# A change to a kernel

A Trainium2 kernel in raw Bass. Each change is traced through the code before it is run; then its result is given, and at the end why.

## The inputs

From the reference program:

~~~python
D_MODEL = 1024
BATCH = 1
SEQ = 256
DEPTH = 2
DEC_BATCH = 8
DEC_SEQ = 1
PAST_LEN = 1024
PAGE_SIZE = 128
N_META = 16
N_EVEN = (DEPTH + 1) // 2
N_ODD = DEPTH // 2
CHUNK = 128
RET_HEADS = 4
RET_DK = 64
RET_DV = 128
S5_WIDTH = 512
S5_GROUP = 16
S5_GROUPS = S5_WIDTH // S5_GROUP
S5_STATE = 64
RWKV_HEAD = 64
RWKV_WIDTH = 512
RWKV_HEADS = RWKV_WIDTH // RWKV_HEAD
LORA_W = 64
LORA_A = 64
LORA_G = 128
RWKV_PROJ = 3 * RWKV_WIDTH + LORA_W + LORA_A + LORA_G
RWKV_GN_EPS = 64e-5
MLA_HEADS = 8
Q_LORA = 384
KV_LORA = 256
QK_NOPE = 64
QK_ROPE = 32
V_HEAD = 64
MLA_WIDTH = MLA_HEADS * V_HEAD
MLA_SCALE = (QK_NOPE + QK_ROPE) ** -0.5
ROPE_THETA = 10000.0
N_EGROUPS = 4
E_PER_GROUP = 4
N_EXPERTS = N_EGROUPS * E_PER_GROUP
FINE_TOPK = 2
D_EXPERT = 256
DN_ALPHA = (2 * DEPTH) ** 0.25
DN_BETA = (8 * DEPTH) ** -0.25
EVEN_IN = 2 * RET_HEADS * RET_DK + 2 * RET_HEADS * RET_DV + S5_WIDTH
EVEN_OUT = RET_HEADS * RET_DV + S5_WIDTH
ODD_OUT = RWKV_WIDTH + MLA_WIDTH
~~~

The reference program's inputs, by name, type and shape:

~~~text
x_prompt: float32 [1, 256, 1024]
x_sample: float32 [8, 1, 1024]
state_ret: float32 [1, 8, 4, 64, 128]
state_s5_re: float32 [1, 8, 32, 64]
state_s5_im: float32 [1, 8, 32, 64]
state_wkv: float32 [1, 8, 8, 64, 64]
state_shift: float32 [1, 8, 1792]
cache_kv: float32 [80, 1, 128, 256]
cache_krope: float32 [80, 1, 128, 32]
page_table: int32 [8, 8]
meta_tokens: float32 [16, 1024]
ev_w_in: float32 [1, 1024, 2048]
ret_gn_g: float32 [1, 512]
ret_gn_b: float32 [1, 512]
s5_a_re: float32 [1, 32, 64]
s5_a_im: float32 [1, 32, 64]
s5_log_dt: float32 [1, 32]
s5_b_re: float32 [1, 32, 64, 16]
s5_b_im: float32 [1, 32, 64, 16]
s5_c_re: float32 [1, 32, 16, 64]
s5_c_im: float32 [1, 32, 16, 64]
s5_d: float32 [1, 512]
s5_w_glu: float32 [1, 512, 512]
s5_b_glu: float32 [1, 512]
ev_w_out: float32 [1, 1024, 1024]
od_w_in: float32 [1, 1024, 2464]
rwkv_mu: float32 [1, 1792]
rwkv_w0: float32 [1, 512]
rwkv_w2: float32 [1, 64, 512]
rwkv_a0: float32 [1, 512]
rwkv_a2: float32 [1, 64, 512]
rwkv_g2: float32 [1, 128, 512]
rwkv_k_k: float32 [1, 512]
rwkv_k_a: float32 [1, 512]
rwkv_r_k: float32 [1, 8, 64]
rwkv_gn_g: float32 [1, 512]
rwkv_gn_b: float32 [1, 512]
mla_q_norm: float32 [1, 384]
mla_w_qb: float32 [1, 384, 768]
mla_kv_norm: float32 [1, 256]
mla_w_uk: float32 [1, 256, 8, 64]
mla_w_uv: float32 [1, 256, 8, 64]
od_w_out: float32 [1, 1024, 1024]
ln1_g: float32 [2, 1024]
ln1_b: float32 [2, 1024]
ln2_g: float32 [2, 1024]
ln2_b: float32 [2, 1024]
moe_w_coarse: float32 [2, 1024, 4]
moe_b_coarse: float32 [2, 4]
moe_w_fine: float32 [2, 4, 1024, 4]
moe_b_fine: float32 [2, 4, 4]
moe_w_gate: float32 [2, 16, 1024, 256]
moe_w_up: float32 [2, 16, 1024, 256]
moe_w_down: float32 [2, 16, 256, 1024]
~~~

## The kernel

This version passes the check below. Parts that the changes do not touch are left out, as marked.

~~~python
import math
from contextlib import ExitStack
import numpy as np
import concourse.bass as bass
from concourse import mybir
F32 = mybir.dt.float32
I32 = mybir.dt.int32
ALU = mybir.AluOpType
ACT = mybir.ActivationFunctionType
AX = mybir.AxisListType
P = 128
D = 1024
# ... lines 13 to 16 left out
TT = [(0, 128), (128, 128), (256, NT - 256)]
# ... lines 18 to 21 left out
RH, RDK, RDV = 4, 64, 128
# ... lines 23 to 25 left out
NCH = NPR // CL
UCOL = NCH + 2 * NB
HCOL = NCH + NB
# ... lines 29 to 38 left out
NE, DE = 16, 256
NG, EG = 4, 4
CAP = P
# ... lines 42 to 53 left out
NCONST = _o
# ... lines 55 to 97 left out
VECS = [("ret_gn_g", 4), ("ret_gn_b", 4), ("s5_d", 4), ("s5_b_glu", 4), ("rwkv_mu", 14), ("rwkv_w0", 4),
        ("rwkv_a0", 4), ("rwkv_k_k", 4), ("rwkv_k_a", 4), ("rwkv_r_k", 4), ("rwkv_gn_g", 4), ("rwkv_gn_b", 4),
# ... lines 100 to 107 left out
SLOTF = 2048
U0 = 6
EV_ORDER = [6, 7, 0, 1, 2, 3, 4, 5]
S_EV, S_GLU, S_EVO = 0, 8, 9
S_MOE = [13, 78]
# ... lines 113 to 119 stand in the diff
        self.n, self.slot, self.deep = 0, 0, len(banks)
    def claim(self):
        if not (isinstance(self.n, int) and self.n < self.deep):
            self.eng.wait_ge(self.free, self.n - (self.deep - 1))
        return self._next()
    def take(self):
        self.eng.wait_ge(self.full, self.n + 1)
        return self._next()
# ... lines 128 to 131 left out
class Steps:
    def __init__(self, eng, own):
        self.eng, self.own, self.n = eng, own, {}
    def mark(self, ins, sem):
        ins.then_inc(sem, 1)
        self.n[sem.name] = self.n.get(sem.name, 0) + 1
    def do(self, ins, sem=None):
        sem = self.own if sem is None else sem
        self.mark(ins, sem)
        self.eng.wait_ge(sem, self.n[sem.name])
# ... lines 142 to 147 left out
def program(nc, a, outs):
    sems = {}
    with ExitStack() as ctx:
# ... lines 151 to 154 left out
        def ev(name):
            if name not in sems:
                sems[name] = sem(name)
            return sems[name]
        CST = sb("consts", [P, NCONST])
# ... lines 160 to 165 left out
        S = sb("scratch", [P, SCRATCH])
        banks = [ctx.enter_context(nc.psum_tensor(f"bank{i}", [P, 512], F32)) for i in range(8)]
        VB, AB = banks[:4], banks[4:]
        v_full, v_free, a_full, a_free = sem("v_full"), sem("v_free"), sem("a_full"), sem("a_free")
# ... lines 170 to 181 left out
        def part(o, *dims):
            n = int(np.prod(dims))
            assert o + n <= SCRATCH, (o, dims)
            v = S[:, o:o + n]
            if len(dims) == 1:
                return v
            names = "abcd"[:len(dims)]
            return v.rearrange("p (" + " ".join(names) + ") -> p " + " ".join(names), **dict(zip(names[1:], dims[1:])))
# ... lines 190 to 195 left out
        ident = cst("ident")
# ... lines 197 to 212 left out
        HS = part(M_HS, 2, GP, HCOL)
# ... lines 214 to 226 left out
        OT, OSQ, OSD = part(M_R3, 4, NT), part(M_R3 + 1120, 4, NT), part(M_R3 + 2240, 4, NT)
        HROW = part(M_R2 + 2240, 4, P)
        H0R = part(30304, 2, P)
        HF = part(M_BB, 2, NB, GP)
        HFP = part(M_BB + 256, 2, GP)
# ... lines 232 to 242 stand in the diff
        PLACE = part(7316, 3)
        CNT = part(7320, NG)
        XTM = part(10752, 3, D)
        XG = part(13824, KD, CAP)
        YG = part(14848, NG, D)
        XW, XSIL, XHB = part(10752, 3, SLOTF), part(16896, 2, NT), part(17456, 2, NT)
        XCT, XC, XROW = part(18016, NT), part(18300, 3, NE), part(18350, NT)
# ... lines 250 to 259 left out
        const_load = (CST[:, P:NCONST], a["consts"][:, P:NCONST])
# ... lines 261 to 279 left out
        for l in range(2):
# ... lines 281 to 283 left out
            router_loads.append((RB[:, l, 0:4], a["moe_b_coarse"][l:l + 1, :].to_broadcast([P, 4])))
            router_loads.append((RB[:, l, 4:20], a["moe_b_fine"][l:l + 1].rearrange("l g e -> l (g e)").to_broadcast([P, 16])))
# ... lines 286 to 296 left out
        for l in range(2):
            for e in range(NE):
# ... lines 299 to 315 left out
        slot_done = {}
        mark = {}
        def bc(v, shape, at):
            return v.unsqueeze(at).to_broadcast(shape)
# ... lines 320 to 326 left out
        GG, K2, CS, RTF, ATF, KTF, BTF, KLF, BLF, BON = (part(13440 + 1120 * i, 4, NT) for i in range(10))
        YW = CS
# ... lines 329 to 346 left out
        OSQ1, OSD1 = part(25872, 4, NT), part(26992, 4, NT)
        MIXR1, MIXS1 = part(28460, 4, NT), part(29580, 4, NT)
# ... lines 349 to 356 left out
        QLP, QLF, CS8, C8T = resv(0, NB, 3, 64), resv(1536, 3, 64), resv(1728, 288), resv(2016, 3, NB)
# ... lines 358 to 374 left out
        def odd_pe(pe, V, A, close, until, slot, used, to_fm, project, fm_sums, out_and_moe):
# ... lines 376 to 514 left out
            fm_sums(YW, cst("blk"), 4, False, "hn_mean", None)
            fm_sums(MSQ, cst("ones"), 3, True, "qa_var", "qa_sq", A)
            fm_sums(OSQ1, cst("blk"), 4, False, "hn_var1", "hn_sq", A)
# ... lines 518 to 551 left out
            for t, (c0, r) in enumerate(TT):
# ... lines 553 to 557 left out
            for t, (c0, r) in enumerate(TT):
# ... lines 559 to 585 left out
            def sample_scores(sm):
# ... lines 587 to 594 left out
                for half in range(2):
                    until(f"kt{sm}{half}")
                    b = V.claim()
                    for k in range(3):
                        ins = pe.matmul(b[0:64, :], QLP[0:96, sm, k, :], KT3[half][k][0:96, :], start=(k == 0), stop=(k == 2))
                    close(V, ins, "scs")
                    kt_read[sm, half] = (v_full, V.n)
# ... lines 602 to 659 left out
            for t, (c0, r) in enumerate(TT):
# ... lines 661 to 665 left out
        def odd_dve(dve, V, s, until, empty, mul, add, sub, centre, scale, out_and_moe):
            dve.wait_ge(ev("od_in"), 16 * len(od_loads))
            b = V.take()
            for m in range(RT_N):
                until(f"od{m}")
                s.mark(sub(DIF[:, m, 1:NPR], PR[:, m, 0:NPR - 1], PR[:, m, 1:NPR]), dve_step)
                s.mark(dve.tensor_scalar(DIF[:, m, 0:1], PR[:, m, 0:1], -1.0, None, ALU.mult), dve_step)
                ins = sub(DIF[:, m, NPR:NT], b[:, NB * m:NB * m + NB], PR[:, m, NPR:NT])
                s.do(ins, v_free if m == RT_N - 1 else None)
                s.mark(dve.scalar_tensor_tensor(XM[:, m, :], DIF[:, m, :], vec("rwkv_mu", m), PR[:, m, :], ALU.mult, ALU.add), ev("xm_ready"))
            dve.wait_ge(ev("xm_ready"), RT_N)
            for q in range(0, RT_N, 4):
                n = min(4, RT_N - q)
# ... lines 679 to 687 stand in the diff
            for m in range(4):
                ins = dve.tensor_tensor_scan(CS[:, m, 0:NPR], cst("scan"), SW[:, m, 0:NPR], 0.0, ALU.mult, ALU.add)
                s.do(ins, ev("cs_ready") if m == 3 else None)
            s.do(sub(ATF[:, :, 0:NPR], CS[:, :, 0:NPR], SW[:, :, 0:NPR]))
            nf = NPR // WC
            chunks = lambda v: v[:, :, 0:nf * WC].rearrange("p m (c l) -> p m c l", l=WC)
            s.do(sub(chunks(KLF), chunks(CS), chunks(CS)[:, :, :, WC - 1:WC].to_broadcast([P, 4, nf, WC])))
            s.do(sub(KLF[:, :, nf * WC:NPR], CS[:, :, nf * WC:NPR], CS[:, :, NPR - 1:NPR].to_broadcast([P, 4, NPR - nf * WC])), ev("exp_in"))
            until("kk_sq")
            s.do(dve.tensor_scalar(E2, E2, 1e-12, None, ALU.max))
            s.do(dve.reciprocal(E2, E2))
# ... lines 699 to 703 left out
            s.mark(dve.tensor_scalar(SMP[:, 0], KK[:, :, cols], -1.0, None, ALU.mult), dve_step)
# ... lines 705 to 709 left out
            for m in range(4):
                b = V.take()
                s.do(mul(BON[:, m, :], b[:, 0:NT], XV[:, m, :]), v_free)
            pc_ = slice(0, NPR)
            s.do(mul(RTF[:, :, pc_], RTF[:, :, pc_], XR[:, :, pc_]))
            s.do(dve.scalar_tensor_tensor(ATF[:, :, pc_], ATF[:, :, pc_], -1.0, KK[:, :, pc_], ALU.mult, ALU.mult))
# ... lines 716 to 725 left out
            for tt, (c0, r) in enumerate(PT):
# ... lines 727 to 730 left out
                def mk(name):
                    return bc(cst(name)[:r, 0:r], [r, 4, r], 1)
# ... lines 733 to 760 left out
                for c in range(nch):
                    s.do(mul(GTM[:, c], bc(cst("id64"), [P, 4, WD], 1), bc(PL[:, :, 4 * tt + c], [P, 4, WD], 2)))
# ... lines 763 to 773 left out
            s.do(dve.tensor_copy(YW[:, :, NPR:NT], b[:, 0:4 * NB].rearrange("p (m b) -> p m b", m=4)), v_free)
            s.do(mul(MSQ, QA, QA), ev("qa_sq"))
            until("yw")
            centre(YW, OSQ1, WD)
            until("qa_var")
            s.do(mul(MSQ[:, 0:2], CKV, CKV), ev("kv_sq"))
            s.do(dve.reciprocal(MSD[:, 0], MSD[:, 0]))
            for m in range(3):
                s.do(dve.scalar_tensor_tensor(QAN[:, m, :], QA[:, m, :], vec("mla_q_norm", m), MSD[:, 0], ALU.mult, ALU.mult), ev("qan_ready") if m == 2 else None)
            until("kv_var")
# ... lines 784 to 792 stand in the diff
            s.do(add(KRR, RT1, RT2), ev("krr_ready"))
# ... lines 794 to 799 stand in the diff
                s.do(mul(RT2[ro], b[ro, 0:NT], cst("sinr")[ro]))
                s.do(mul(RT1[ro], Q96[ro, h, :], cst("cosr")[ro]))
                s.do(add(Q96[ro, h, :], RT1[ro], RT2[ro]), v_free)
            s.do(dve.tensor_copy(K96[ro], bc(KRR[ro], [32, MH, NT], 1)), ev("k96_rope"))
            for t, (c0, r) in enumerate(TT):
# ... lines 805 to 816 stand in the diff
            for sm in range(NB):
                s.do(dve.tensor_copy(QLP[0:96, sm, :, 8 * sm:8 * sm + 8], QLF[0:96, :, 8 * sm:8 * sm + 8]), ev("qlp_ready") if sm == NB - 1 else None)
            def take_scores(h):
                for t, (c0, r) in enumerate(PT):
                    b = V.take()
                    if c0:
                        s.do(dve.tensor_scalar(SCM[:r, h % 2, t, 0:c0], b[:r, 0:c0], SCALE, None, ALU.mult))
                    s.do(dve.scalar_tensor_tensor(SCM[:r, h % 2, t, c0:c0 + r], b[:r, c0:c0 + r], SCALE, cst("causal")[:r, 0:r], ALU.mult, ALU.add), v_free)
                    s.do(dve.tensor_reduce(STAT[:r, h % 2, t, 0:1], SCM[:r, h % 2, t, 0:c0 + r], AX.X, ALU.max, negate=True), ev("s_ready"))
            take_scores(0)
            for h in range(MH):
                for t, (c0, r) in enumerate(PT):
                    dve.wait_ge(ev("p_exp"), 3 * h + t + 1)
                    st = STAT[:r, h % 2, t, :]
                    s.do(dve.reciprocal(st[:, 2:3], st[:, 1:2]))
                    p = SCM[:r, h % 2, t, 0:c0 + r]
                    s.do(dve.tensor_scalar(p, p, st[:, 2:3], None, ALU.mult), ev("p_ready") if t == 2 else None)
# ... lines 834 to 844 left out
            s.do(dve.tensor_reduce(STS[0:64, 0:1], SCS[0:64, :], AX.X, ALU.max, negate=True))
            s.do(dve.tensor_scalar(STS[0:64, 0:1], STS[0:64, 0:1], SCALE, None, ALU.mult), ev("ss_ready"))
            dve.wait_ge(ev("ps_exp"), 1)
            s.do(dve.reciprocal(STS[0:64, 2:3], STS[0:64, 1:2]))
            s.do(dve.tensor_scalar(SCS[0:64, :], SCS[0:64, :], STS[0:64, 2:3], None, ALU.mult), ev("ps_ready"))
# ... lines 850 to 861 left out
            s.do(dve.tensor_copy(STS[:, 3:4], MIXS1[:, 0, NPR:NPR + 1]), ev("mix_ready"))
            out_and_moe(1)
            for t, (c0, r) in enumerate(TT):
                for h in range(2):
                    empty(YOUT[:r, t, 512 * h:512 * h + 512], 512, r)
        def odd_act(act, A, s, empty, std, moe):
# ... lines 868 to 881 left out
            for m in range(4):
                empty(GG[:, m, :], NT)
# ... lines 884 to 886 left out
            act.activation(ATF[:, :, 0:NPR], ATF[:, :, 0:NPR], ACT.Exp, scale=-DECAY).then_inc(ev("exps"), 1)
            act.activation(KLF[:, :, 0:NPR], KLF[:, :, 0:NPR], ACT.Exp, scale=DECAY).then_inc(ev("exps"), 1)
            act.activation(RTF[:, :, 0:NPR], CS[:, :, 0:NPR], ACT.Exp, scale=-DECAY).then_inc(ev("exps"), 1)
            act.activation(KTF[:, :, 0:NPR], CS[:, :, 0:NPR], ACT.Exp, scale=DECAY).then_inc(ev("exps"), 1)
            act.activation(PL[:, :, 0:8], CS[:, :, WC - 1:8 * WC:WC], ACT.Exp, scale=-DECAY)
            act.activation(PL[:, :, 8], CS[:, :, NPR - 1], ACT.Exp, scale=-DECAY).then_inc(ev("exps"), 1)
            act.activation(SMP[:, 1], SW[:, :, NPR:NT], ACT.Exp, scale=-DECAY).then_inc(ev("exps"), 1)
            for tt, (c0, r) in enumerate(PT):
                b = A.take()
                act.activation(YW[:, :, c0:c0 + r], b[:, 0:4 * r].rearrange("p (h x) -> p h x", h=4), ACT.Copy).then_inc(a_free, 1)
            empty(MSD[:, 0, :], NT, ACT.Sqrt, scale=1.0 / QL, bias=eps[1e-6])
            std(OSD1, WD, 64e-5, 4)
            empty(MSD[:, 1, :], NT, ACT.Sqrt, scale=1.0 / KVL, bias=eps[1e-6])
# ... lines 900 to 909 left out
            for h in range(MH):
# ... lines 911 to 919 left out
                act.activation(MIXS1[o:o + 64, h // 2, 0:NPR], b[o:o + 64, 0:NPR], ACT.Copy).then_inc(a_free, 1)
            act.wait_ge(ev("ss_ready"), 1)
            act.activation(SCS[0:64, :], SCS[0:64, :], ACT.Exp, bias=STS[0:64, 0:1], scale=SCALE, accum_out=STS[0:64, 1:2]).then_inc(ev("ps_exp"), 1)
            moe(1)
        def odd_pool(pool, s):
            def sum_start(l):
                pool.wait_ge(ev("ln_done"), KD * (2 * l + 1))
                pool.tensor_scalar(RES[:, :, :], XT[:, :, :], ALPHA, None, ALU.mult).then_inc(ev("sum_start"), 1)
# ... lines 928 to 949 left out
            q_ = [bc(SV5[:, q, :], sh, 1) for q in range(5)]
            for half in range(2):
                hs = slice(16 * half, 16 * half + 16)
                st, tt = WKS[:, hs, :], pool.tensor_tensor
                s.do(tt(TS, st, q_[0], ALU.mult))
                row_sums(SAS[:, hs])
                s.do(tt(st, st, q_[1], ALU.mult))
                s.do(tt(TS, bc(SAS[:, hs], sh, 2), q_[2], ALU.mult))
                s.do(tt(st, st, TS, ALU.add))
                s.do(tt(TS, bc(SVV[:, hs], sh, 2), q_[3], ALU.mult))
                s.do(tt(st, st, TS, ALU.add), ev("wks_ready"))
                s.do(tt(TS, st, q_[4], ALU.mult))
# ... lines 962 to 966 left out
            pool.wait_ge(ev("wkv_out"), 16 * 2)
# ... lines 968 to 973 left out
        def odd_sp(sp, store, fill, over_capacity_sp):
# ... lines 975 to 980 left out
            store(outs[9][0].rearrange("b h (two i) j -> (b h two) i j", two=2), WKS, "wkv_out")
            sp.wait_ge(*mark["swo"])
            store(outs[8][0, 0].rearrange("h i j -> i h j"), SWO[0:WD], "wkv_out")
# ... lines 984 to 993 left out
            sp.wait_ge(ev("wkv_out"), 16 * 2)
# ... lines 995 to 1000 left out
            for n in range(S_ODO + 3, S_MOE[1] + 3 * NE):
# ... lines 1002 to 1009 left out
        def _(pe):
            V, A = Ring(pe, VB, v_full, v_free), Ring(pe, AB, a_full, a_free)
            def close(ring, ins, name=None):
                ins.then_inc(ring.full, 1)
                if name:
                    mark[name] = (ring.free, ring.n)
            def until(name):
                pe.wait_ge(*mark[name])
            def slot(n):
                pe.wait_ge(w_in[n % NSLOT], landed(n))
            def used(n, ring):
                slot_done[n] = (ring.full, ring.n)
            def to_fm(src, name, r_of=TT, tiles=4):
# ... lines 1023 to 1026 left out
                    close(V, ins, name)
            def project(n, m2, width, src, kt, ring, name, cols=None):
                b = ring.claim()
                w = SLOT_view(SLOT, n, kt, width)
                for k in range(kt):
                    ins = pe.matmul(b[:, 0:NT], w[:, k, P * m2:P * m2 + P], src[:, k, :], start=(k == 0), stop=(k == kt - 1))
# ... lines 1033 to 1039 stand in the diff
            pe.wait_ge(ev("s5_in"), 16 * len(s5_loads))
            b = V.claim()
            for j in range(2):
                for t in range(2):
                    ins = pe.transpose(b[:, P * (2 * j + t):P * (2 * j + t) + P], CN[:, j, t, :], ident)
            close(V, ins, "c_turned")
            until("x_fm")
            for j in range(8):
                if j == 2:
                    until("proj1")
                    for t, (c0, r) in enumerate(TT):
# ... lines 1051 to 1056 left out
                    for j2 in range(4):
                        ins = pe.transpose(b[:, GP * j2:GP * j2 + GP], ROWS[0:GP, 11 + j2, :], ident[:GP, :GP])
                    close(V, ins, "s5_vecs")
                slot(S_EV + j)
                for m2 in range(2):
                    project(S_EV + j, m2, 256, XT, KD, A, f"proj{j}")
                used(S_EV + j, A)
            until("proj3")
            for m in range(4):
                b = V.claim()
                close(V, pe.matmul(b[:, 0:NT], cst("perm64"), QK[:, m, :], start=True, stop=True), f"rope{m}")
            pe.wait_ge(ev("bi_ready"), 1)
            for j in range(2):
                for g in range(0, GP, 4):
                    b = A.claim()
                    for i in range(4):
# ... lines 1073 to 1095 left out
            close(V, ins, "h0")
# ... lines 1097 to 1135 left out
            for t, (c0, r) in enumerate(TT):
# ... lines 1137 to 1141 left out
            for t, (c0, r) in enumerate(TT):
# ... lines 1143 to 1185 left out
            def ln_sums(c, free0):
                b = V.claim()
                for m in range(KD):
                    pe.wait_ge(v_free, free0 + m + 1)
# ... lines 1190 to 1200 left out
            def over_capacity_pe(l):
                pe.wait_ge(ev("over_known"), l + 1)
                over = pe.value_load(OVER[0:1, l:l + 1], min_val=0, max_val=1)
                with pe.If(over > 0):
                    until(f"moe_out{l}")
                    pe.wait_ge(ev(f"x_comb{l}"), 1)
                    for t, (c0, r) in enumerate(TT):
                        ins = pe.transpose(banks[7][0:NE, c0:c0 + r], XC[:r, t, :], ident[:r, :r])
                    ins.then_inc(ev(f"x_full{l}"), 1)
                    pe.wait_ge(ev(f"x_comb{l}"), 2)
                    with pe.Fori(0, NE) as e:
# ... lines 1212 to 1218 left out
                        pe.matmul(banks[6][:, 0:NT], cst("ones")[0:NE, :], XROW[0:NE, :], start=True, stop=True).then_inc(ev(f"x_full{l}"), 1)
# ... lines 1220 to 1225 left out
                    pe.wait_ge(ev(f"x_dve{l}"), 2 * NE + 2)
            def out_and_moe(l, s_out):
                mixr, mixs = ((MIXR, MIXS), (MIXR1, MIXS1))[l]
                pe.wait_ge(ev("mix_ready"), 2 * (l + 1))
# ... lines 1230 to 1243 left out
                for t, (c0, r) in enumerate(TT):
# ... lines 1245 to 1248 left out
                for t, (c0, r) in enumerate(TT):
# ... lines 1250 to 1256 left out
                one = lambda t: RT[:TT[t][1], 0, t, 0:NG]
                for t, (c0, r) in enumerate(TT):
                    for u in range(t):
                        pe.matmul(b[:, NG * t:NG * t + NG], cst("ones"), one(u), start=(u == 0), stop=False)
                    pe.matmul(b[:, NG * t:NG * t + NG], cst("before")[:r, :], one(t), start=(t == 0), stop=True)
                for t, (c0, r) in enumerate(TT):
# ... lines 1263 to 1266 left out
                def pack(g):
                    for kh in range(4):
                        b = V.claim()
                        for k2 in range(2):
                            k = 2 * kh + k2
                            for t, (c0, r) in enumerate(TT):
                                sel = DSP[:r, t, g, :] if isinstance(g, int) else DSP[:r, t, bass.ds(g, 1), :].rearrange("p a c -> p (a c)")
                                ins = pe.matmul(b[:, CAP * k2:CAP * k2 + CAP], XTM[:r, t, P * k:P * k + P], sel, start=(t == 0), stop=(t == 2))
                        close(V, ins)
                pack(0)
                for g in range(NG):
                    b = A.claim()
# ... lines 1279 to 1301 stand in the diff
                def gate_up(e, i):
                    wait_fill(e, 0, i)
                    wait_fill(e, 1, i)
                    n = s0 + 3 * e
                    for ring, w in ((A, SLOT_view(SLOT, n, KD, DE)), (V, SLOT_view(SLOT, n + 1, KD, DE))):
                        b = ring.claim()
                        for f in range(2):
# ... lines 1309 to 1343 stand in the diff
                    b = V.claim()
                    for g in range(NG):
                        ins = pe.matmul(b[:, 0:NT], YG[:, g, P * m:P * m + P], DSPT[:, g, :], start=(g == 0), stop=(g == NG - 1))
                    close(V, ins, f"moe_out{l}")
                over_capacity_pe(l)
# ... lines 1349 to 1352 left out
        def _(dve):
            V = Ring(dve, VB, v_full, v_free)
            s = Steps(dve, dve_step)
            def until(name):
                dve.wait_ge(*mark[name])
            def empty(dst, width=None, rows=P):
                b = V.take()
                src = b[:rows, 0:width or int(np.prod(dst.shape[1:]))]
                s.do(dve.tensor_copy(dst, src if len(dst.shape) == 2 else src.rearrange("p (a b) -> p a b", a=dst.shape[1])), v_free)
            def mul(o, x, y):
                return dve.tensor_tensor(o, x, y, ALU.mult)
            def add(o, x, y):
                return dve.tensor_tensor(o, x, y, ALU.add)
# ... lines 1366 to 1376 left out
            dt = bc(row[2][:, 4:6], [GP, 2, SP_N], 2)
# ... lines 1378 to 1381 left out
            s.do(dve.tensor_scalar(t2, t1, 1.0 / (2 * math.pi), None, ALU.mult))
# ... lines 1383 to 1385 left out
            for c in (c1, c2, 2 * math.pi - c1 - c2):
                s.do(dve.scalar_tensor_tensor(t1, t2, -c, t1, ALU.mult, ALU.add))
            PI = 3.1415925
            s.do(dve.tensor_scalar(t2, t1, math.pi / 2, None, ALU.add))
            s.do(dve.tensor_scalar(t3, t2, PI, -2 * math.pi, ALU.is_gt, ALU.mult))
# ... lines 1391 to 1399 left out
            s.do(dve.reciprocal(t4, t0))
# ... lines 1401 to 1409 left out
            for t, (c0, r) in enumerate(TT):
# ... lines 1411 to 1417 left out
            def cmul(ore, oim, xr, xi, yr, yi, last=None, q1=q1, q2=q2):
# ... lines 1419 to 1430 left out
                s.do(add(oim, w1, w2), last)
            for lo, n in ((1, 1), (1, 2), (1, 4)):
                step = [bc(PW[:, j, n, :], [P, n, GP], 1) for j in range(2)]
                cmul(PW[:, 0, n + 1:2 * n + 1, :], PW[:, 1, n + 1:2 * n + 1, :], PW[:, 0, 1:n + 1, :], PW[:, 1, 1:n + 1, :], *step)
            fb = [bc(SV[:, 2 + j, :], [P, GP, SC_N], 2) for j in range(2)]
            cmul(BB[:, 0], BB[:, 1], BRAW[:, 0], BRAW[:, 1], *fb, ev("bb_ready"))
            sh = [P, GP, CL + 1, SC_N]
            cc = [bc(CTT[:, j], sh, 2) for j in range(2)]
            pw = [bc(PW[:, j].rearrange("p l g -> p g l"), sh, 3) for j in range(2)]
# ... lines 1440 to 1446 left out
            s.do(dve.tensor_scalar(CP[:, 1], w1, -1.0, None, ALU.mult), ev("cp_ready"))
            rt1, rt2 = q1[:, 0:NT], q2[:, 0:NT]
            for m in range(4):
                scale = RDK ** -0.5 if m < 2 else 1.0
                b = V.take()
                s.do(dve.scalar_tensor_tensor(rt2, b[:, 0:NT], scale, cst("sind"), ALU.mult, ALU.mult))
                s.do(dve.scalar_tensor_tensor(rt1, QK[:, m, :], scale, cst("cosd"), ALU.mult, ALU.mult))
# ... lines 1454 to 1470 left out
            ar = bc(PW[:, 0, CL, :], [P, 2, GP], 1)
            ai = bc(PW[:, 1, CL, :], [P, 2, GP], 1)
# ... lines 1473 to 1481 left out
            h0 = [HS[:, j, :, NCH:HCOL].rearrange("p g b -> p b g") for j in range(2)]
            ab = [bc(SV[:, j, :], [P, NB, GP], 1) for j in range(2)]
            cmul(HF[:, 0], HF[:, 1], h0[0], h0[1], *ab, None, q1, q2)
# ... lines 1485 to 1488 left out
            for m in range(4):
                b = V.take()
                s.do(dve.scalar_tensor_tensor(YF[:, m, :], UF[:, m, :], vec("s5_d", m), b[:, 0:NT], ALU.mult, ALU.add), v_free)
            until("glu")
            s.do(mul(MIXS, ZF, YF), ev("mix_ready"))
            for t, (c0, r) in enumerate(TT):
                empty(KTOK[:r, t, :], 256, r)
            for t, (c0, r) in enumerate(TT):
# ... lines 1497 to 1500 left out
            for t, (c0, r) in enumerate(PT):
                ins = mul(KDT[:r, t, :].rearrange("p (h d) -> p h d", h=RH), KTOK[:r, t, :].rearrange("p (h d) -> p h d", h=RH),
                          bc(kd[:r, t, :], [r, RH, RDK], 2))
# ... lines 1504 to 1510 left out
            s.do(mul(TOUT, bc(KS, [P, 16, RDV], 2), bc(VS, [P, 16, RDV], 1)))
            s.do(dve.scalar_tensor_tensor(RETS, RETS, cst("gam"), TOUT, ALU.mult, ALU.add), ev("rets_ready"))
            s.do(mul(TOUT, RETS, bc(QS, [P, 16, RDV], 2)))
            s.do(dve.tensor_reduce(PARTO, TOUT.rearrange("p d v -> p v d"), AX.X, ALU.add), ev("parto_ready"))
# ... lines 1515 to 1518 left out
            def centre(x, sq, n):
                for m in range(4):
                    b = V.take()
                    s.do(dve.scalar_tensor_tensor(x[:, m, :], b[:, 0:NT], -1.0 / n, x[:, m, :], ALU.mult, ALU.add), v_free)
                s.do(mul(sq, x, x), ev("hn_sq"))
            def scale(x, sd, g, bias, out, last):
                until(last)
                s.do(dve.reciprocal(sd, sd))
                s.do(mul(x, x, sd))
                for m in range(4):
                    s.do(dve.tensor_scalar(out[:, m, :], x[:, m, :], vec(g, m), vec(bias, m), ALU.mult, ALU.add))
            until("o_fm")
            centre(OT, OSQ, RDV)
            scale(OT, OSD, "ret_gn_g", "ret_gn_b", OT, "hn_var")
            until("proj7")
            s.do(mul(MIXR, OT, GATE), ev("mix_ready"))
            def layer_norm(c):
                b = V.take()
                for m in range(KD):
                    ins = dve.scalar_tensor_tensor(RES[:, m, :], b[:, 0:NT], -1.0 / D, RES[:, m, :], ALU.mult, ALU.add)
                    s.mark(ins, ev("ln_centred") if m < KD - 1 else v_free)
                dve.wait_ge(ev("lsd_ready"), c + 1)
                s.do(dve.reciprocal(LSD, LSD))
                for m in range(KD):
                    s.mark(mul(RES[:, m, :], RES[:, m, :], LSD), ev("ln_scaled"))
            def out_and_moe(l):
                for m in range(KD):
                    b = V.take()
                    s.do(dve.scalar_tensor_tensor(RES[:, m, :], XT[:, m, :], ALPHA, b[:, 0:NT], ALU.mult, ALU.add), v_free)
# ... lines 1548 to 1550 left out
                for t, (c0, r) in enumerate(TT):
                    b = V.take()
                    s.do(add(LG[:r, t, :], b[:r, 0:20], RB[:r, l, :]), v_free)
                R = [RT[:, i, :, 0:4] for i in range(10)]
                r1 = [RT[:, i, :, 8:9] for i in range(10)]
                rank = bc(cst("rank"), [P, 3, 4], 1)
                b4 = lambda v: v.to_broadcast([P, 3, 4])
                def pack_taken():
                    for kh in range(4):
                        b = V.take()
                        s.do(dve.tensor_copy(XG[:, 2 * kh:2 * kh + 2, :], b[:, 0:2 * CAP].rearrange("p (k c) -> p k c", k=2)), v_free)
                def first_max(x, onehot, mx, tmp, tmp1, sem=None):
                    s.do(dve.tensor_reduce(mx, x, AX.X, ALU.max))
                    s.do(dve.tensor_tensor(tmp, x, b4(mx), ALU.is_equal))
                    s.do(mul(tmp, tmp, rank))
                    s.do(dve.tensor_reduce(tmp1, tmp, AX.X, ALU.max))
                    s.do(dve.tensor_tensor(onehot, tmp, b4(tmp1), ALU.is_equal), sem)
# ... lines 1568 to 1576 stand in the diff
                s.do(dve.tensor_reduce(PLACE, POS, AX.X, ALU.add))
                s.do(dve.tensor_reduce(CNT[:, 0:1], CNT, AX.X, ALU.max))
                s.do(dve.tensor_scalar(OVER[:, l:l + 1], CNT[:, 0:1], CAP + 0.5, None, ALU.is_gt), ev("over_known"))
                for g in range(NG):
                    for t in range(3):
# ... lines 1582 to 1587 stand in the diff
                s.do(dve.tensor_reduce(R[3], w16.rearrange("p t (g e) -> p t e g", g=4), AX.X, ALU.add))
                first_max(R[3], R[4], r1[3], R[1], r1[1])
                s.do(dve.scalar_tensor_tensor(R[5], R[4], -BIG, R[3], ALU.mult, ALU.add))
                first_max(R[5], R[6], r1[4], R[1], r1[1])
                s.do(sub(r1[5], r1[4], r1[3]), ev("lf_diff"))
                dve.wait_ge(ev("lc_exp"), 2 * l + 2)
                s.do(dve.tensor_scalar(r1[6], r1[5], 1.0, None, ALU.add))
                s.do(dve.reciprocal(r1[6], r1[6]))
                s.do(mul(r1[6], r1[6], r1[2]))
                s.do(mul(r1[7], r1[6], r1[5]))
# ... lines 1598 to 1639 stand in the diff
                    s.do(add(RES[:, m, :], RES[:, m, :], b[:, 0:NT]), v_free)
                over = dve.value_load(OVER[0:1, l:l + 1], min_val=0, max_val=1)
                with dve.If(over > 0):
                    mine = ev(f"x_dve{l}")
                    t34 = [P, 3, 4]
                    dve.tensor_scalar(PLACE, PLACE, CAP - 0.5, None, ALU.is_gt).then_inc(mine, 1)
                    dve.wait_ge(mine, 1)
                    dve.tensor_tensor(R[4], R[4], bc(PLACE, t34, 2), ALU.mult).then_inc(mine, 1)
                    dve.wait_ge(mine, 2)
                    mul(g4(XC), bc(R[0], [P, 3, 4, 4], 3), bc(R[4], [P, 3, 4, 4], 2)).then_inc(ev(f"x_comb{l}"), 1)
                    dve.wait_ge(ev(f"x_full{l}"), 1)
                    dve.tensor_copy(XCT[0:NE, :], banks[7][0:NE, 0:NT]).then_inc(ev(f"x_comb{l}"), 1)
                    dve.wait_ge(ev(f"x_comb{l}"), 2)
                    with dve.Fori(0, NE) as e:
                        mul(XROW[0:NE, :], XCT[0:NE, :], ident[0:NE, bass.ds(e, 1)].to_broadcast([NE, NT])).then_inc(ev(f"x_row{l}"), 1)
# ... lines 1655 to 1666 left out
                layer_norm(2 * l + 1)
            dve.wait_ge(ev("stores"), 16 * 6)
            out_and_moe(0)
            odd_dve(dve, V, s, until, empty, mul, add, sub, centre, scale, out_and_moe)
        @block.scalar
# ... lines 1672 to 1682 stand in the diff
            for m in range(4):
                empty(UF[:, m, :], NT)
            act.wait_ge(ev("s5_in"), 16 * len(s5_loads))
            act.activation(ROWS[0:GP, 2, 4:6], LDT, ACT.Exp).then_inc(ev("dt_ready"), 1)
            act.wait_ge(ev("mag_arg"), 1)
# ... lines 1688 to 1698 left out
            for j in range(2):
                for g in range(0, GP, 4):
                    b = A.take()
                    act.activation(BIT[:, j, g:g + 4, :], b[:, :].rearrange("p (g f) -> p g f", g=4), ACT.Copy).then_inc(a_free, 1)
# ... lines 1703 to 1708 left out
            for q in range(8):
                b = A.take()
                act.activation(Y[0:HCOL, :, P * (q // 2):P * (q // 2) + P].rearrange("p t (g two c) -> p two g t c", two=2, c=SC_N)[:, q % 2],
                               b[0:HCOL, :].rearrange("p (g t c) -> p g t c", g=4, t=CL), ACT.Copy).then_inc(a_free, 1)
# ... lines 1713 to 1720 left out
            def std(sd, n, e, ring_tiles):
                for m in range(ring_tiles):
                    empty(sd[:, m, :], NT, ACT.Sqrt, scale=1.0 / n, bias=eps[e])
            std(OSD, RDV, 1e-5, 4)
            def layer_norm(c, g, bias, l):
# ... lines 1726 to 1732 left out
                act.activation(LSD, b[:, 0:NT], ACT.Sqrt, scale=1.0 / D, bias=eps[1e-5]).then_inc(ev("lsd_ready"), 1)
                act.wait_ge(ev("lsd_ready"), c + 1)
                act.nop().then_inc(a_free, 1)
                for m in range(KD):
                    act.wait_ge(ev("ln_scaled"), KD * c + m + 1)
                    act.activation(XT[:, m, :], RES[:, m, :], ACT.Identity, scale=vec(g, KD * l + m), bias=vec(bias, KD * l + m)).then_inc(ev("ln_done"), 1)
            def moe(l):
                layer_norm(2 * l, "ln1_g", "ln1_b", l)
                for t, (c0, r) in enumerate(TT):
                    for h in range(2):
                        empty(XTM[:r, t, 512 * h:512 * h + 512], 512, rows=r)
                act.wait_ge(ev("lc_shift"), l + 1)
                act.activation(RT[:, 2, :, 0:4], RT[:, 2, :, 0:4], ACT.Exp).then_inc(ev("lc_exp"), 1)
                act.wait_ge(ev("lf_diff"), l + 1)
# ... lines 1747 to 1766 stand in the diff
                    with act.Fori(0, NE) as e:
                        act.wait_ge(ev(f"x_full{l}"), e + 2)
                        act.activation(XSIL[:, 0, :], banks[4][:, 0:NT], ACT.Silu)
                        act.activation(XSIL[:, 1, :], banks[5][:, 0:NT], ACT.Silu).then_inc(ev(f"x_sil{l}"), 1)
                layer_norm(2 * l + 1, "ln2_g", "ln2_b", l)
            moe(0)
            odd_act(act, A, s, empty, std, moe)
        @block.gpsimd
        def _(pool):
# ... lines 1776 to 1782 left out
            bb = [BB[:, j].unsqueeze(2).to_broadcast(sh) for j in range(2)]
            w1, w2 = TP[:, 0], TP[:, 1]
            def powers(j):
                return PW[:, j, CL - 1::-1, :].rearrange("p l g -> p g l").unsqueeze(3).to_broadcast(sh)
            for o, (x, y, op) in enumerate(((0, 0, ALU.subtract), (0, 1, ALU.add))):
                for h in range(0, GP, 8):
                    g = slice(h, h + 8)
                    s.mark(pool.tensor_tensor(w1[:, g], bb[0][:, g], powers(x if o == 0 else 1)[:, g], ALU.mult), pool_step)
                    s.do(pool.tensor_tensor(w2[:, g], bb[1][:, g], powers(1 if o == 0 else 0)[:, g], ALU.mult))
                    last = o == 1 and h == 8
                    s.do(pool.tensor_tensor(BI[:, o, g], w1[:, g], w2[:, g], op), ev("bi_ready") if last else None)
# ... lines 1794 to 1806 left out
        def _(sp):
            out_n = {}
            def store(dst, src, sem="stores"):
                sp.dma_start(dst, src).then_inc(ev(sem), 16)
                out_n[sem] = out_n.get(sem, 0) + 16
            def fill(n):
                if n >= NSLOT:
                    sp.wait_ge(*slot_done[n - NSLOT])
                for dst, src in fills[n]:
                    sp.dma_start(dst, src).then_inc(w_in[n % NSLOT], 16)
            def over_capacity_sp(l):
# ... lines 1818 to 1820 left out
                with sp.If(over > 0):
                    for e in range(NE):
# ... lines 1823 to 1826 left out
                    sp.wait_ge(ev(f"x_w{l}"), 48 * NE)
# ... lines 1828 to 1832 left out
            for t, (c0, r) in enumerate(TT):
# ... lines 1834 to 1849 left out
            for t, (c0, r) in enumerate(TT):
# ... lines 1851 to 1869 left out
_INS = ["x_prompt", "x_sample", "state_ret", "state_s5_re", "state_s5_im", "state_wkv", "state_shift", "cache_kv",
# ... lines 1871 to 1873 left out
        "rwkv_r_k", "rwkv_gn_g", "rwkv_gn_b", "mla_q_norm", "mla_w_qb", "mla_kv_norm", "mla_w_uk", "mla_w_uv",
# ... lines 1875 to 1894 left out
~~~

## The check

Each version is built for the chip and then run in the instruction-level simulator with its race detector on. The run must end, and the outputs must be finite and agree with the reference within bounds. A version can fail by a data race, a semaphore race, a deadlock, NaN or inf, wrong values, a read of memory that it has not written, or a refusal by the build. The simulator fills memory that was never written with NaN and refuses most reads of bytes that still belong to an earlier tile.

## Change 1, to the kernel above

~~~diff
--- before.py
+++ after.py
@@ -113,7 +113,8 @@
 S_OD = 61
 S_QB, S_UKV, S_ODO = 71, 73, 74
 V_GROUP = 16
-V_UP, V_DOWN = [1, 2, 5, 8], [4, 7, 10, 16]
+V_UP, V_DOWN = [-1, 0, 3, 6], [2, 5, 8, 14]
+A_GATE = [-1, 0, 1, 2]
 class Ring:
     def __init__(self, eng, banks, full, free):
         self.eng, self.banks, self.full, self.free = eng, banks, full, free
@@ -232,11 +233,9 @@
         RETS = resv(0, 16, RDV)
         KS, QS, VS = part(M_BB + 512, 16), part(M_BB + 528, 16), part(M_BB + 544, RDV)
         PARTO = part(M_BB + 672, RDV)
-        CB = part(0, EG, NG, CAP)
         SIL, HB = part(2048, 2, 2, CAP), part(2560, 2, 2, CAP)
-        TM = part(3072, 2, 2, CAP)
         LG, RT = part(3584, 3, 20), part(3650, 10, 3, 16)
-        WGT = part(4136, NG, CAP)
+        WG = part(4136, NG, EG)
         DSP = part(4648, 3, NG, CAP)
         DSPT = part(6184, NG, NT)
         POS = part(7304, 3, NG)
@@ -679,9 +678,9 @@
                 b = V.take()
                 s.do(dve.tensor_copy(SHO[0:NB + 1, P * q:P * q + P * n], b[0:NB + 1, 0:P * n]), v_free)
             v4 = lambda name, w=NT: bc(vec(name, 0, 4), [P, 4, w], 2)
-            until("as")
             s.do(mul(KK, XK, v4("rwkv_k_k")))
             s.do(mul(E1, KK, KK), ev("kk_sq_in"))
+            until("as")
             s.do(dve.tensor_scalar(E3, AS, -1.0, None, ALU.add))
             s.do(mul(E3, E3, v4("rwkv_k_a")))
             s.do(dve.scalar_tensor_tensor(K2, E3, 1.0, XK, ALU.add, ALU.mult))
@@ -784,9 +783,6 @@
             s.do(dve.reciprocal(MSD[:, 1], MSD[:, 1]))
             for m in range(2):
                 s.do(dve.scalar_tensor_tensor(CNF[:, m, :], CKV[:, m, :], vec("mla_kv_norm", m), MSD[:, 1], ALU.mult, ALU.mult), ev("cnf_ready") if m == 1 else None)
-            scale(YW, OSD1, "rwkv_gn_g", "rwkv_gn_b", YW, "hn_var1")
-            s.do(add(YW, YW, BON))
-            s.do(mul(MIXR1, YW, GG), ev("mix_ready"))
             b = V.take()
             s.do(mul(RT2, b[:, 0:NT], cst("sinr")), v_free)
             s.do(mul(RT1, KRF, cst("cosr")))
@@ -794,6 +790,11 @@
             for q in range(4):
                 b = V.take()
                 s.do(dve.tensor_copy(WUKT[0:64, 2 * q:2 * q + 2, :], b[0:64, :].rearrange("p (h c) -> p h c", h=2)), v_free)
+            scale(YW, OSD1, "rwkv_gn_g", "rwkv_gn_b", YW, "hn_var1")
+            s.do(add(YW, YW, BON))
+            s.do(mul(MIXR1, YW, GG), ev("mix_ready"))
+            dve.wait_ge(ev("wkv_out"), 16 * 2)
+            s.do(dve.memset(QLP[0:96], 0.0))
             ro = slice(64, 96)
             for h in range(MH):
                 b = V.take()
@@ -805,12 +806,10 @@
                 empty(VM[:r, t, :], 512, r)
             for t, (c0, r) in enumerate(TT):
                 empty(CT9[:r, t, :], 288, r)
-            dve.wait_ge(ev("wkv_out"), 16 * 2)
             empty(CS8[0:NB, :], 288, NB)
             b = V.take()
             s.do(dve.tensor_copy(C8T[0:96], b[0:96, 0:3 * NB].rearrange("p (k b) -> p k b", k=3)), v_free)
             b = V.take()
-            s.do(dve.memset(QLP[0:96], 0.0))
             s.do(dve.tensor_copy(QLF[0:96, 0:2, :], b[0:96, 0:128].rearrange("p (k f) -> p k f", k=2)))
             s.do(dve.tensor_copy(QLF[0:64, 2, :], b[0:64, 128:192]), v_free)
             s.do(dve.tensor_copy(QLF[ro, 2, :].rearrange("p (b h) -> p b h", b=NB), Q96[ro, :, NPR:NT].rearrange("p h b -> p b h")))
@@ -1033,7 +1032,6 @@
                 close(ring, ins, name)
             pe.wait_ge(ev("x_in"), 16 * len(x_loads))
             to_fm(XTOK, "x_fm", tiles=KD)
-            pe.wait_ge(ev("consts_in"), 16)
             pe.wait_ge(ev("vec_in"), 16 * len(vec_loads))
             b = V.claim()
             close(V, pe.transpose(b[:, 0:NVEC], VROW[:NVEC, :], ident[:NVEC, :NVEC]), "vec_cols")
@@ -1279,23 +1277,7 @@
                     for t, (c0, r) in enumerate(TT):
                         ins = pe.transpose(b[:, c0:c0 + r], DSP[:r, t, g, :], ident[:r, :r])
                     close(A, ins, f"dspt{l}")
-                pe.wait_ge(ev("comb_ready"), l + 1)
-                b = V.claim()
-                for t, (c0, r) in enumerate(TT):
-                    ins = pe.matmul(b[0:EG, :], RT[:r, 4, t, 0:EG], DSP[:r, t, :, :].rearrange("p g c -> p (g c)"), start=(t == 0), stop=(t == 2))
-                close(V, ins, "wgt")
-                until("wgt")
-                for e in range(EG):
-                    b = A.claim()
-                    close(A, pe.matmul(b[:, :], ident[0:EG, e:e + 1].to_broadcast([EG, P]), WGT[0:EG, :, :].rearrange("p g c -> p (g c)"), start=True, stop=True), f"gates{l}")
                 s0 = S_MOE[l]
-                va, aa = V.n, A.n
-                mark[f"moe{l}"] = (va, aa)
-                for e in range(NE):
-                    g, j = e // EG, e % EG
-                    slot_done[s0 + 3 * e] = (a_full, aa + e + 1)
-                    slot_done[s0 + 3 * e + 1] = (v_full, va + V_GROUP * g + V_UP[j])
-                    slot_done[s0 + 3 * e + 2] = (v_full, va + V_GROUP * g + (V_DOWN[j] if e < NE - 1 else V_GROUP - 4))
                 def wait_fill(e, what, i):
                     n = s0 + 3 * e + what
                     pe.wait_ge(w_in[n % NSLOT], landed(n) + 16 * (3 * EG // NSLOT) * i)
@@ -1309,35 +1291,50 @@
                             for k in range(KD):
                                 ins = pe.matmul(b[:, CAP * f:CAP * f + CAP], w[:, k, P * f:P * f + P], XG[:, k, :], start=(k == 0), stop=(k == KD - 1))
                         close(ring, ins)
-                def down(e, i, h0):
+                def down(e, i):
                     wait_fill(e, 2, i)
-                    pe.wait_ge(ev("h_ready"), h0 + e + 1)
+                    pe.wait_ge(v_free, V_UP[e] + i * V_GROUP + mark[f"moe{l}"][0])
                     w = SLOT_view(SLOT, s0 + 3 * e + 2, 2, D)
                     for h in range(2):
                         b = V.claim()
                         for f in range(2):
                             ins = pe.matmul(b[:, :], HB[:, e % 2, f, :], w[:, f, 512 * h:512 * h + 512], start=(f == 0), stop=(f == 1))
                         close(V, ins)
-                def group(i, last):
-                    h0 = NE * l + EG * i
-                    pe.wait_ge(v_free, V.n - 2)
-                    gate_up(0, i)
-                    gate_up(1, i)
-                    down(0, i, h0)
+                def turn(i, last):
+                    down(0, i)
                     gate_up(2, i)
-                    down(1, i, h0)
+                    down(1, i)
                     gate_up(3, i)
-                    down(2, i, h0)
+                    down(2, i)
                     if not last:
                         pack(i + 1)
-                    down(3, i, h0)
+                    down(3, i)
+                    if not last:
+                        pe.wait_ge(v_free, V.n - 2)
+                        gate_up(0, i + 1)
+                        gate_up(1, i + 1)
+                pe.wait_ge(v_free, V.n)
+                gate_up(0, 0)
+                gate_up(1, 0)
+                pe.wait_ge(ev("comb_ready"), l + 1)
+                b = V.claim()
+                for g in range(NG):
+                    for t, (c0, r) in enumerate(TT):
+                        ins = pe.matmul(b[:, EG * g:EG * g + EG], DSP[:r, t, g, :], RT[:r, 4, t, 0:EG], start=(t == 0), stop=(t == 2))
+                close(V, ins, "weights")
+                va, aa = V.n, A.n
+                mark[f"moe{l}"] = (va, aa)
+                for e in range(NE):
+                    g, j = e // EG, e % EG
+                    slot_done[s0 + 3 * e] = (a_full, aa + EG * g + A_GATE[j])
+                    slot_done[s0 + 3 * e + 1] = (v_full, va + V_GROUP * g + V_UP[j])
+                    slot_done[s0 + 3 * e + 2] = (v_full, va + V_GROUP * g + (V_DOWN[j] if e < NE - 1 else 10))
                 with pe.Fori(0, NG - 1) as i:
-                    vn, an = V.n, A.n
                     V.n, A.n = va + i * V_GROUP, aa + i * EG
-                    group(i, False)
+                    turn(i, False)
                 V.n, A.n = va + V_GROUP * (NG - 1), aa + EG * (NG - 1)
-                group(NG - 1, True)
-                assert V.n == va + V_GROUP * NG - 4 and A.n == aa + NE
+                turn(NG - 1, True)
+                assert V.n == va + V_GROUP * (NG - 1) + 10 and A.n == aa + EG * NG - 2
                 moe0 = V.n
                 pe.wait_ge(v_free, V.n)
                 for m in range(KD):
@@ -1568,9 +1565,6 @@
                 lc = LG[:, :, 0:4]
                 first_max(lc, R[0], r1[0], R[1], r1[1], ev("group_ready"))
                 s.do(sub(R[2], lc, b4(r1[0])), ev("lc_shift"))
-                dve.wait_ge(ev("lc_exp"), 2 * l + 1)
-                s.do(dve.tensor_reduce(r1[2], R[2], AX.X, ALU.add))
-                s.do(dve.reciprocal(r1[2], r1[2]))
                 b = V.take()
                 s.do(mul(POS, R[0], b[:, 0:12].rearrange("p (t g) -> p t g", t=3)))
                 s.do(dve.tensor_copy(CNT, b[:, 12:16]), v_free)
@@ -1582,6 +1576,9 @@
                         ins = dve.tensor_scalar(DSP[:, t, g, :], cst("iota"), PLACE[:, t:t + 1], R[0][:, t, g:g + 1], ALU.is_equal, ALU.mult)
                 s.do(ins, ev("dispatch_ready"))
                 pack_taken()
+                dve.wait_ge(ev("lc_exp"), 2 * l + 1)
+                s.do(dve.tensor_reduce(r1[2], R[2], AX.X, ALU.add))
+                s.do(dve.reciprocal(r1[2], r1[2]))
                 w16 = RT[:, 9, :, :]
                 g4 = lambda v: v.rearrange("p t (g e) -> p t g e", g=4)
                 s.do(mul(g4(w16), g4(LG[:, :, 4:20]), bc(R[0], [P, 3, 4, 4], 3)))
@@ -1598,42 +1595,47 @@
                 s.do(mul(R[4], R[4], b4(r1[6])))
                 s.do(mul(R[6], R[6], b4(r1[7])))
                 s.do(add(R[4], R[4], R[6]), ev("comb_ready"))
-                b = V.take()
-                s.do(dve.tensor_copy(WGT[0:EG, :, :], b[0:EG, :].rearrange("p (g c) -> p g c", g=NG)), v_free)
                 va, aa = mark[f"moe{l}"]
-                assert V.n == va
-                until(f"gates{l}")
                 def at(v, g):
                     return v[:, g, :] if isinstance(g, int) else v[:, bass.ds(g, 1), :].rearrange("p a c -> p (a c)")
-                def gated(e, i):
+                def gated(e, silu_free):
                     b = V.take()
-                    dve.wait_ge(a_free, aa + e + 1 + EG * i)
-                    s.do(mul(TM[:, e % 2], b[:, 0:2 * CAP].rearrange("p (f c) -> p f c", f=2), SIL[:, e % 2, :, :]), v_free)
-                    s.mark(mul(HB[:, e % 2, :, :], TM[:, e % 2], bc(at(CB[:, e], i), [P, 2, CAP], 1)), ev("h_ready"))
+                    dve.wait_ge(a_free, silu_free)
+                    s.mark(mul(HB[:, e % 2, :, :], b[:, 0:2 * CAP].rearrange("p (f c) -> p f c", f=2), SIL[:, e % 2, :, :]), v_free)
                 def down_taken(e, i):
+                    w = at(WG, i)[:, e:e + 1]
                     for h in range(2):
                         b = V.take()
                         y = at(YG, i)[:, 512 * h:512 * h + 512]
-                        s.do(dve.tensor_copy(y, b[:, :]) if e == 0 else add(y, y, b[:, :]), v_free)
-                def group(i, last):
-                    gated(0, i)
-                    gated(1, i)
+                        if e == 0:
+                            ins = dve.tensor_scalar(y, b[:, :], w, None, ALU.mult)
+                        else:
+                            ins = dve.scalar_tensor_tensor(y, b[:, :], w, y, ALU.mult, ALU.add)
+                        s.do(ins, v_free)
+                def turn(i, last):
                     down_taken(0, i)
-                    gated(2, i)
+                    gated(2, aa + A_GATE[2] + i * EG)
                     down_taken(1, i)
-                    gated(3, i)
+                    gated(3, aa + A_GATE[3] + i * EG)
                     down_taken(2, i)
                     if not last:
                         pack_taken()
                     down_taken(3, i)
-                free0, h0 = s.n["v_free"], s.n.get("h_ready", 0)
+                    if not last:
+                        gated(0, aa + EG + A_GATE[0] + i * EG)
+                        gated(1, aa + EG + A_GATE[1] + i * EG)
+                gated(0, aa + A_GATE[0])
+                gated(1, aa + A_GATE[1])
+                b = V.take()
+                s.do(dve.tensor_copy(WG, b[:, 0:NG * EG].rearrange("p (g e) -> p g e", g=NG)), v_free)
+                assert V.n == va
+                free0 = s.n["v_free"]
                 with dve.Fori(0, NG - 1) as i:
                     V.n = va + i * V_GROUP
                     s.n["v_free"] = free0 + i * V_GROUP
-                    group(i, False)
+                    turn(i, False)
                 V.n, s.n["v_free"] = va + V_GROUP * (NG - 1), free0 + V_GROUP * (NG - 1)
-                group(NG - 1, True)
-                s.n["h_ready"] = h0 + NE
+                turn(NG - 1, True)
                 dve.wait_ge(ev("sum_start"), l + 1)
                 for m in range(KD):
                     b = V.take()
@@ -1672,11 +1674,11 @@
         def _(act):
             A = Ring(act, AB, a_full, a_free)
             s = Steps(act, act_step)
-            act.dma_start(*const_load).then_inc(ev("consts_in"), 16)
             for dst, src in s5_loads:
                 act.dma_start(dst, src).then_inc(ev("s5_in"), 16)
             for dst, src in vec_loads:
                 act.dma_start(dst, src).then_inc(ev("vec_in"), 16)
+            act.dma_start(*const_load).then_inc(ev("consts_in"), 16)
             def empty(dst, width, f=ACT.Copy, rows=P, **kw):
                 b = A.take()
                 return act.activation(dst, b[:rows, 0:width], f, **kw).then_inc(a_free, 1)
@@ -1747,20 +1749,22 @@
                 act.activation(RT[:, 5, :, 8:9], RT[:, 5, :, 8:9], ACT.Exp).then_inc(ev("lc_exp"), 1)
                 for g in range(NG):
                     empty(DSPT[:, g, :], NT)
-                for e in range(EG):
-                    empty(CB[:, e, :, :].rearrange("p g c -> p (g c)"), 512)
                 va, aa = mark[f"moe{l}"]
-                assert A.n == aa
-                def silu(e, i):
-                    if not (e < 2 and isinstance(i, int) and i == 0):
-                        act.wait_ge(v_free, (va - V_GROUP + V_UP[e + 2] if e < 2 else va + V_UP[e - 2]) + i * V_GROUP)
+                def silu(e):
                     b = A.take()
                     act.activation(SIL[:, e % 2, :, :].rearrange("p f c -> p (f c)"), b[:, 0:2 * CAP], ACT.Silu).then_inc(a_free, 1)
-                with act.Fori(0, NG) as i:
+                def turn(i, last):
+                    for e, up in ((2, V_UP[0]), (3, V_UP[1])) + (() if last else ((0, V_UP[2]), (1, V_UP[3]))):
+                        act.wait_ge(v_free, va + up + i * V_GROUP)
+                        silu(e)
+                silu(0)
+                silu(1)
+                assert A.n == aa
+                with act.Fori(0, NG - 1) as i:
                     A.n = aa + i * EG
-                    for e in range(EG):
-                        silu(e, i)
-                A.n = aa + NE
+                    turn(i, False)
+                A.n = aa + EG * (NG - 1)
+                turn(NG - 1, True)
                 act.wait_ge(ev("over_known"), l + 1)
                 over = act.value_load(OVER[0:1, l:l + 1], min_val=0, max_val=1)
                 with act.If(over > 0):
~~~

### Trace

1. Hunks in order.
- V_UP/V_DOWN are renumbered and A_GATE added.
- CB, TM and WGT go; WG = part(4136, 4, 4) arrives.
- KK and E1 move ahead of `until("as")`.
- In the odd layer, the YW scale/MIXR1 block moves after the KRR rope and WUKT copies. The `wkv_out` wait and QLP memset move before the Q96 loop.
- PE loses its early `consts_in` wait.
- PE MoE: gates are computed as one "weights" bank, with a rotated turn.
- DVE MoE: the `lc_exp` wait moves later, `h_ready` goes, and the weight is applied in down_taken.
- ACT: const_load is issued later, and the silu loop is rotated.

2. V numbering. Before the loop PE closes up0 (va-2), up1 (va-1) and weights (va). Turn i=0: down0 1,2; up2 3; down1 4,5; up3 6; down2 7,8; pack 9-12; down3 13,14; next up0 15, up1 16. That is V_GROUP=16. For g>=1, V_UP -1 and 0 are exact (15 = 16-1). For g=0 they are one late: up0 at va-2 is waited for as va-1. Middle turn i=1 repeats with base 16. The last turn has no pack: down2 7,8; down3 9,10, matching the 10 in slot_done and the assert va+48+10.

3. Does the late g=0 value deadlock the fills? The slot of up0 is released at v_full >= va-1, which is up1's close. Only a ring of three slots would make up1's own fill wait for that. `NSLOT` is in left-out lines; with four or more, up1's fill waits on a different slot (with four, gate0's, at a_full aa-1). Up1's slot waits for weights, which needs comb_ready; DVE reaches that without any later fill. Nothing printed shows a three-slot ring.

4. A numbering. Gates 0 and 1 close at aa-1 and aa; turn 0 closes aa+1, aa+2, aa+3, aa+4. A_GATE plus 4g gives those numbers. The last turn ends at aa+14 = aa+16-2, as asserted. ACT takes four DSPT banks, silu(0), silu(1), then `assert A.n == aa`; this agrees. Each turn advances V by 16 and A by 4, so four-bank rotation stays aligned inside Fori.

5. Removing `h_ready`: what orders HB before down? `pe.wait_ge(v_free, V_UP[e] + i * V_GROUP + mark[...][0])`. down(0,0) waits va-1, reached by gated(1), after gated(0). down(1,0) waits va, the WG copy, after both. down(2,0) waits va+3, exactly gated(2), whose v_free increment is attached to the HB write. down(3,0) waits va+6. The mark is set before turn is called. Turn 1, down(0): va+15, the release of gated(0, next).

6. Overwrites. gated(2) writes HB[0] after taking up2's bank; PE issued down(0) earlier, and the Trainium skill's TensorE page says matmuls complete in program order. SIL[0]: silu(2) waits va-1, past gated(0)'s read; silu(3) waits va, past gated(1); next silu(0) waits va+3, past gated(2); next silu(1) waits va+6. gated reads SIL behind `dve.wait_ge(a_free, silu_free)` with aa-1, aa, aa+1, aa+2, aa+3. All match ACT releases.

7. XG. First gate_up follows `pe.wait_ge(v_free, V.n)` after pack(0). Later ones follow `V.n - 2` with V.n = va+14, so va+12, the last pack release. pack_taken overwrites XG only after a pack bank is full, after gate_up(3) on PE. Closed.

8. Weights arithmetic. lhsT DSP[:r,t,g,:] is r by 128 and rhs RT[:r,4,t,0:4] is r by 4, giving out[slot, e] at columns 4g..4g+3. Four start=True groups share a bank: does a later start damage an earlier one? The Trainium skill's PSUM page says first_mm clears bits, not data, and each group is finished before the next starts. WG[slot,g,e] is then a per-partition scalar on down output, whose partitions are slots. Scaling after a linear down projection equals scaling HB. e=0 writes y, others add it, so no unwritten read. tensor_scalar and scalar_tensor_tensor have one PSUM tensor input plus SBUF operands. The scalar has a register offset inside Fori; the slice is still [P,1], and no printed rule forbids it.

9. The moved `lc_exp` wait. ACT copies XTM before its exp, so the old wait carried XTM to dispatch_ready and hence to pack(0). Does PE still wait for XTM? Lines 1250-1256 and 1263-1266 are left out; the deciding line is unseen. RT[2] is not touched by DVE between lc_shift and the new wait. ACT needs lc_shift and later lf_diff, both DVE work that does not need DSPT, so no cycle: PE's gate_up A claim waits for DSPT frees, ACT waits lf_diff, DVE computes it after pack_taken.

10. `consts_in`. Is ident covered? const_load is CST[:, P:NCONST], and the passing to_fm used its transposes after only x_in, so the vec transpose has ident too. The first printed PE read of other constants is perm64, after proj3, and through V.claim it follows several DVE releases. Whether another engine or PE line waits consts_in is left out. This is a real residual risk.

11. KK and E1. RT_N tiles XM are written by DVE and closed by `dve.wait_ge(ev("xm_ready"), RT_N)`; XK looks like a slice of XM. AS is first read after until("as"). Placements of KK and E1 are unseen.

12. Moved YW block. It takes no V bank, so take order is unchanged. mix_ready still totals four at `2 * (l + 1)`. RT1, RT2 and WUKT are now written before YW, BON, GG and OSD1 are read; the places of the first three are left out, and an alias would give wrong values. No overlap is printed.

13. QLP memset: the wait for 32 on wkv_out precedes it, and the reader copies come later, as do the CS8 writes. wkv_out needs WKS and swo; no DVE work printed between the new and old place feeds either. QLP is zero before its diagonal copies. No cycle appears.

14. Weighing: the counts close on first, middle and last trips. The riskiest new access is PE's read of HB without h_ready, closed by the v_free wait in down. Unseen are consts_in coverage, XTM ordering and RT aliasing; none shows a fault. The forecast is a pass.

Verdict before the run: it passes the check (chance of passing: 75 in 100).

### Result

The version failed with a data race.

~~~text
RaceCondition: Single-core race (core 0)
READ(consts) without proper synchronization with prior op WRITE(consts) that updates consts_in to 16, but this READ only waited on consts_in >= 0. The prior op is SDMA packets on HWDGE queue of Activation (qActDynamicHW) engines 0,1,2,3,4,5,6,7,8,9,10,11,12,13,14,15 (#31 on engine 0).
Prior Instruction I-7721 : ACT DMACopy out=[dt.float32@consts_set+128:[[4653, 128], [1, 4525]]] in=[dt.float32@in_consts_set+128:[[4653, 128], [1, 4525]]] queue=qActDynamicHW mode=Copy oob_is_err=True cce_op=AluOpType.bypass single_packet=False ant_dge_precooked=True  update:S[consts_in]+=16
Current Instruction I-263 :  PE Matmult wait:S[v_free]>=11 out=[dt.float32@bank2_set:[[512, 128], [1, 280]]] in=[dt.float32@scratch_set:[[30700, 128], [1, 280]], dt.float32@consts_set+448:[[4653, 128], [1, 128]]] start_tensor_calc=True stop_tensor_calc=True tile_size=(128, 128) tile_position=(0, 0)  update:S[v_full]++1
~~~

## Trying a fix

The message says PE read the consts tile while having waited only for consts_in >= 0; the Activation queue DMA from column 128 raises it to 16. Its v_free >= 11 identifies the reader: eight x_fm banks, vec_cols, c_turned, likely three proj1 tiles and s5_vecs precede V bank 14, so the claim waits for 14 - 3 = 11 on bank2. That is rope0, reading perm64. Step 10 names perm64, but DVE releases do not show that the constants landed. Deleting PE's `pe.wait_ge(ev("consts_in"), 16)` set it off. PE must wait before rope0, early enough that DVE inherits the order through its V takes. Before `until("proj1")` does both and still frees vec_cols, c_turned and the first two projections.

~~~diff
--- before.py
+++ after.py
@@ -1045,4 +1045,5 @@
             for j in range(8):
                 if j == 2:
+                    pe.wait_ge(ev("consts_in"), 16)
                     until("proj1")
                     for t, (c0, r) in enumerate(TT):
~~~

PE now waits for 16 before rope0, and its later V closes carry that order to DVE's `sind` and `cosd` reads. ACT issues the load at its start with no printed wait before it, so no cycle appears, and no bank count changes. A left-out read of constants by another engine could come earlier, and the moved `lc_exp` wait may hide a race on XTM; neither is shown, so a pass is likely. Chance of passing: 84 in 100.

The patched version passed the check.

The run confirms that a PE wait for `consts_in` ahead of `rope0` removes the race; nothing was run on a chip. It cures the fault but adds more order than the printed reads need: the `proj1` turns and projections 2 to 7 now wait too. A wait after `until("proj3")` would still stand ahead of `rope0`. The count of banks before `rope0` rests partly on left-out lines: those of `to_fm`, and those of the `proj1` tiles and `s5_vecs`. No race on XTM appeared.

## Why change 1 failed

The deciding rule comes from the Trainium skill's DMA page: only the full completion semaphore shows that data has landed. Neither queue order nor the semaphore of a DMA issued before the load, such as `vec_in` and `s5_in` here, does. Before the change, PE's early wait protected every later PE read of the constants, since PE issues in order. A chip is exposed to stale constants without it (not run).

The trace in hindsight. Step 10 failed. It found the right read, then wrote "through V.claim it follows several DVE releases" as if that ordered the constants, and called the rest a residual risk.

It did not name the releases, and it left open whether any of them depends on `const_load`. The printed code has `claim` wait on `self.free` only. The printed PE waits between the deleted line and `perm64` name `vec_in`, `s5_in`, marks and slots, not `consts_in`. The other half of the change pushed the load later. That put it behind the `s5_in` and `vec_in` loads on the Activation queue. A wait for the load by another engine in left-out lines could still have ordered the read; the message shows that nothing did.

Step 14 repeated the error in "none shows a fault" and chose the HB read as the riskiest access.

The recounts of V and A in steps 2, 4 and 5 hold. The message reports no fault there, and the patched version keeps that code.

To carry over. When an engine's wait on a DMA semaphore is removed, find the first read of the loaded bytes by that engine, and by each engine that took its order from that wait, and require ahead of each proof that the data has landed, such as a wait that depends on that DMA's full count. A ring release counts if its releaser had waited before it for that count, or for something that another engine issued after that engine's own wait for the count; a release by itself shows nothing of the load.
